# Pooling and gated linear recurrence block with squared-ReLU MLP and gated embedding

A Trainium2 kernel in Tile, and a series of changes to it. Each change is traced through the code, then its result is given.

The kernel keeps the residual stream transposed in `h` (eight [128, 1024] slices of one tile) and runs the mixer, the MLP and the gated embedding one after another. TensorE forms each weight product from high and low parts that ScalarE, VectorE and GpSimd split off, while `weights()` fetches and splits the next weight block one step ahead. The MLP uses a seven-product block scheme: sixteen up steps (`up_first`, then fifteen `up_pair` calls) accumulate into `T[0]`/`T[1]` or `T[2]`/`T[3]` by parity and store squared activations to DRAM as `ACT`. Four down chunks then reload them as `X`, turn the four blocks into sums and differences, split the operands into a ring of `A` tiles through `prepare`, and add seven products into `H`. Tile accesses in program order give the dependencies from which the semaphores are generated, and pools opened and closed by `space` and `leave` reuse the same SBUF bytes.

## The reference

~~~python
import jax, jax.numpy as jnp
from jax import lax
import numpy as np
D_MODEL = 1024
BATCH = 1
SEQ = 1024
DEPTH = 1
D_MIX = D_MODEL
D_POOL = D_MIX // 2
D_LRU = D_MIX - D_POOL
POOL_WINDOWS = (2, 4, 8, 16)
N_POOL_GROUPS = len(POOL_WINDOWS)
POOL_GROUP_WIDTH = D_POOL // N_POOL_GROUPS
LRU_HEADS = 8
LRU_BLOCK = D_LRU // LRU_HEADS
CONV_WIDTH = 4
LRU_C = 8.0
D_FF = 4 * D_MODEL
PLE_DIM = 256
RMS_EPS = 1e-6
D_IN_PROJ = D_POOL + D_LRU + D_LRU
kernel_name = "hybrid_pool_rglru_block"
def rms_norm(x, g):
    xf = x.astype(jnp.float32)
    y = xf * lax.rsqrt(jnp.mean(xf * xf, axis=-1, keepdims=True) + RMS_EPS)
    return (y * g.astype(jnp.float32)).astype(x.dtype)
def multiscale_pool_mixer(u, pool_w, pool_b, pool_scale):
    B, S, _ = u.shape
    ug = u.reshape(B, S, N_POOL_GROUPS, POOL_GROUP_WIDTH).astype(jnp.float32)
    csum = jnp.cumsum(ug, axis=1)
    t = jnp.arange(S)
    outs = []
    for g, w in enumerate(POOL_WINDOWS):
        c = csum[:, :, g]
        c_lag = jnp.pad(c, ((0, 0), (w, 0), (0, 0)))[:, :S]
        count = jnp.minimum(t + 1, w).astype(jnp.float32)
        outs.append((c - c_lag) / count[None, :, None] - ug[:, :, g])
    d = jnp.stack(outs, axis=2).astype(u.dtype)
    y = jnp.einsum('bsgc,gcd->bsgd', d, pool_w) + pool_b
    return y.reshape(B, S, D_POOL) * pool_scale
def causal_depthwise_conv(u, w, b):
    S = u.shape[1]
    upad = jnp.pad(u, ((0, 0), (CONV_WIDTH - 1, 0), (0, 0)))
    y = b
    for k in range(CONV_WIDTH):
        y = y + upad[:, k:k + S] * w[k]
    return y
def _linear_recurrence_combine(c1, c2):
    a1, b1 = c1
    a2, b2 = c2
    return a1 * a2, a2 * b1 + b2
def rg_lru(u, gate_a_w, gate_a_b, gate_x_w, gate_x_b, lru_L):
    B, S, W = u.shape
    uh = u.reshape(B, S, LRU_HEADS, LRU_BLOCK)
    r = jax.nn.sigmoid(jnp.einsum('bshi,hij->bshj', uh, gate_a_w) + gate_a_b).reshape(B, S, W)
    i = jax.nn.sigmoid(jnp.einsum('bshi,hij->bshj', uh, gate_x_w) + gate_x_b).reshape(B, S, W)
    log_a = LRU_C * r.astype(jnp.float32) * jax.nn.log_sigmoid(lru_L.astype(jnp.float32))
    a = jnp.exp(log_a)
    mult = jnp.sqrt(-jnp.expm1(2.0 * log_a))
    is_first = (jnp.arange(S) == 0)[None, :, None]
    mult = jnp.where(is_first, 1.0, mult)
    b = mult * (i * u).astype(jnp.float32)
    _, h = lax.associative_scan(_linear_recurrence_combine, (a, b), axis=1)
    return h.astype(u.dtype)
def setup_inputs(seed: int = 0) -> dict:
    key = jax.random.key(seed)
    ks = jax.random.split(key, 24)
    f32 = jnp.float32
    nrm = lambda k, shape, scale: jax.random.normal(k, shape, f32) * scale
    gain = lambda k, shape: 1.0 + 0.05 * jax.random.normal(k, shape, f32)
    L = DEPTH
    rad = jnp.sqrt(jax.random.uniform(ks[12], (L, D_LRU), f32, 0.9 ** 2, 0.999 ** 2))
    lru_L = jnp.log(rad) - jnp.log1p(-rad)
    return {
        "x": jax.random.normal(ks[0], (BATCH, SEQ, D_MODEL), f32),
        "p": jax.random.normal(ks[1], (DEPTH, BATCH, SEQ, PLE_DIM), f32),
        "norm_mix_g": gain(ks[2], (L, D_MODEL)),
        "w_in": nrm(ks[3], (L, D_MODEL, D_IN_PROJ), D_MODEL ** -0.5),
        "pool_w": nrm(ks[4], (L, N_POOL_GROUPS, POOL_GROUP_WIDTH, POOL_GROUP_WIDTH), POOL_GROUP_WIDTH ** -0.5),
        "pool_b": nrm(ks[5], (L, N_POOL_GROUPS, POOL_GROUP_WIDTH), 0.01),
        "pool_scale": gain(ks[6], (L, D_POOL)),
        "conv_w": nrm(ks[7], (L, CONV_WIDTH, D_LRU), CONV_WIDTH ** -0.5),
        "conv_b": nrm(ks[8], (L, D_LRU), 0.01),
        "gate_a_w": nrm(ks[9], (L, LRU_HEADS, LRU_BLOCK, LRU_BLOCK), LRU_BLOCK ** -0.5),
        "gate_a_b": nrm(ks[10], (L, LRU_HEADS, LRU_BLOCK), 0.01),
        "gate_x_w": nrm(ks[11], (L, LRU_HEADS, LRU_BLOCK, LRU_BLOCK), LRU_BLOCK ** -0.5),
        "gate_x_b": nrm(ks[13], (L, LRU_HEADS, LRU_BLOCK), 0.01),
        "lru_L": lru_L,
        "w_out": nrm(ks[14], (L, D_MIX, D_MODEL), D_MIX ** -0.5),
        "norm_mlp_g": gain(ks[15], (L, D_MODEL)),
        "w_up": nrm(ks[16], (L, D_MODEL, D_FF), D_MODEL ** -0.5),
        "w_down": nrm(ks[17], (L, D_FF, D_MODEL), D_FF ** -0.5),
        "norm_ple_g": gain(ks[18], (L, D_MODEL)),
        "w_ple_gate": nrm(ks[19], (L, D_MODEL, D_MODEL), D_MODEL ** -0.5),
        "b_ple_gate": nrm(ks[20], (L, D_MODEL), 0.01),
        "w_ple_proj": nrm(ks[21], (L, PLE_DIM, D_MODEL), PLE_DIM ** -0.5),
        "norm_final_g": gain(ks[22], (D_MODEL,)),
    }
def reference(x, p, norm_mix_g, w_in, pool_w, pool_b, pool_scale, conv_w, conv_b,
              gate_a_w, gate_a_b, gate_x_w, gate_x_b, lru_L, w_out, norm_mlp_g,
              w_up, w_down, norm_ple_g, w_ple_gate, b_ple_gate, w_ple_proj, norm_final_g):
    h = x
    for l in range(DEPTH):
        z = rms_norm(h, norm_mix_g[l])
        proj = z @ w_in[l]
        u_pool = proj[..., :D_POOL]
        u_lru = proj[..., D_POOL:D_POOL + D_LRU]
        u_gate = proj[..., D_POOL + D_LRU:]
        y_pool = multiscale_pool_mixer(u_pool, pool_w[l], pool_b[l], pool_scale[l])
        xb = causal_depthwise_conv(u_lru, conv_w[l], conv_b[l])
        y_lru = rg_lru(xb, gate_a_w[l], gate_a_b[l], gate_x_w[l], gate_x_b[l], lru_L[l])
        y_lru = y_lru * jax.nn.gelu(u_gate)
        h = h + jnp.concatenate([y_pool, y_lru], axis=-1) @ w_out[l]
        z = rms_norm(h, norm_mlp_g[l])
        h = h + jnp.square(jax.nn.relu(z @ w_up[l])) @ w_down[l]
        z = rms_norm(h, norm_ple_g[l])
        gate = jax.nn.sigmoid(z @ w_ple_gate[l] + b_ple_gate[l])
        h = h + gate * (p[l] @ w_ple_proj[l])
    return rms_norm(h, norm_final_g)
_drawn_inputs = setup_inputs
def setup_inputs(seed=0):
    import zlib
    import numpy as np
    out = dict(_drawn_inputs(seed))
    spreads = {}
    factors = {'pool_b': 8.0,
     'conv_b': 6.399,
     'gate_a_b': 64.0,
     'gate_x_b': 64.0,
     'norm_ple_g': 23.814,
     'b_ple_gate': 200.0}
    for name, (base, spread) in spreads.items():
        noise = np.random.default_rng([zlib.crc32(name.encode()), seed]).standard_normal(out[name].shape)
        drawn = base * np.exp(spread * noise) if base else spread * noise
        out[name] = __import__('jax').numpy.asarray(drawn.astype(out[name].dtype))
    for name, factor in factors.items():
        out[name] = (out[name] * factor).astype(out[name].dtype)
    return out
~~~

## The kernel

This version passes the check below.

~~~python
from contextlib import ExitStack
import concourse.bass as bass
import concourse.tile as tile
from concourse import mybir
from concourse._compat import with_exitstack
F32 = mybir.dt.float32
F32R = mybir.dt.float32r
AF = mybir.ActivationFunctionType
ALU = mybir.AluOpType
P = 128
S = 1024
D = 1024
DFF = 4096
HALF = 512
EPS = 1e-6
WARM = 17
LATER = ((), (0, 1), (2, 3), (4, 5), (6, 7), (), ())
LAST_POOL = (3, 6)
GROUPS = (slice(0, 512), slice(512, 768), slice(768, 1024))
NT = D // P
ORDER = ((0, 1, 2, 3, 4, 5, 6, 7), (2, 3, 4, 5, 6, 7, 0, 1), (0, 1, 4, 5, 6, 7, 2, 3))
FETCH = ((0, 1, 2, 3), (0, 1), (2, 3))
NLRU = 4
NPOOL = 4
WINDOWS = (2, 4, 8, 16)
TAPS = 4
CHUNK = 8
NCHUNK = DFF // P // CHUNK
NPAIR = DFF // P // 2
PLE = 256
COLS = {}
_n = 0
for _name, _w in (
    ("g_mix", 8), ("g_mlp", 8), ("g_ple", 8), ("g_fin", 8), ("pool_b", 4), ("pool_s", 4),
    ("conv_w", 16), ("conv_b", 4), ("ga_b", 4), ("gx_b", 4), ("lru_l", 4), ("b_ple", 8),
):
    COLS[_name] = _n
    _n += _w
NVEC = _n
@with_exitstack
def block_kernel(
    ctx: ExitStack,
    tc: tile.TileContext,
    xT: bass.AP,
    pT: bass.AP,
    vec: bass.AP,
    w_lru: bass.AP,
    w_in: bass.AP,
    pool_w: bass.AP,
    gates: bass.AP,
    w_out: bass.AP,
    w_up: bass.AP,
    w_down: bass.AP,
    w_gate: bass.AP,
    w_proj: bass.AP,
    outT: bass.AP,
):
    nc = tc.nc
    pool = ctx.enter_context(tc.tile_pool(name="pool", bufs=1))
    wp = ctx.enter_context(tc.tile_pool(name="wp", bufs=2))
    pp = ctx.enter_context(tc.tile_pool(name="pp", bufs=2, space=bass.MemoryType.PSUM))
    pd = ctx.enter_context(tc.tile_pool(name="pd", bufs=4, space=bass.MemoryType.PSUM))
    def fixed(name, dt):
        return pool.tile([P, S], dt, name=name)
    h_all = pool.tile([P, NT, S], F32, name="h")
    H = [h_all[:, i] for i in range(NT)]
    T = [fixed(f"t{i}", F32) for i in range(6)]
    A = [(fixed(f"ah{i}", F32R), fixed(f"al{i}", F32R)) for i in range(NT)]
    spaces = {}
    def space(name, n, dt):
        spaces[name] = ExitStack()
        sb = spaces[name].enter_context(tc.tile_pool(name=name, bufs=1))
        return [sb.tile([P, S], dt, name=f"{name}{i}") for i in range(n)]
    def leave(name):
        spaces.pop(name).close()
    def pairs(tiles):
        return list(zip(tiles[::2], tiles[1::2]))
    R = fixed("rstd", F32)
    HL = pool.tile([P, 4, HALF], F32R, name="hl")
    dram = ctx.enter_context(tc.tile_pool(name="act", bufs=1, space=bass.MemoryType.DRAM))
    ACT = [
        [[dram.tile([P, S], F32, name=f"act{c}_{ij}_{tp}") for tp in range(2)] for ij in range(4)]
        for c in range(NCHUNK)
    ]
    B = pairs(space("y", 12, F32R)) + pairs(space("y2", 4, F32R))
    def bank(name):
        return pd.tile([P, HALF], F32, tag="pd", name=name)
    def banks(name):
        return pp.tile([P, S], F32, tag="pp", name=name)
    HALVES = FIRST, SECOND = slice(0, HALF), slice(HALF, S)
    turn = []
    def psum(name, one=False):
        turn.append(name)
        if one or len(turn) % 2 == 1:
            return [(slice(0, S), banks(name))]
        return [(hs, bank(f"{name}_{hs.start}")) for hs in HALVES]
    def f32(ap):
        return ap.bitcast(F32)
    def col(name, i):
        c = COLS[name] + i
        return vecs[:, c : c + 1]
    def split(src, hi, lo, g=None, eng=None):
        if g is None:
            nc.scalar.activation(hi, src, AF.Copy)
            (eng or nc.vector).tensor_tensor(lo, src, f32(hi), ALU.subtract)
        else:
            nc.scalar.activation(hi, src, AF.Identity, scale=g)
            nc.vector.scalar_tensor_tensor(lo, src, g, f32(hi), ALU.mult, ALU.subtract)
    def raw_tile(name):
        return wp.tile([P, S], F32, tag="raw", name=f"{name}_raw")
    def weight_tiles(name):
        return [wp.tile([P, S], F32R, tag=f"w{x}", name=f"{name}_{x}") for x in ("hi", "lo")]
    def load_weights(src, name, width=S, eng=None):
        raw = raw_tile(name)[:, :width]
        hi, lo = (t[:, :width] for t in weight_tiles(name))
        nc.sync.dma_start(raw, src)
        split(raw, hi, lo, eng=eng)
        return hi, lo
    def split_weights(name, *srcs):
        hi, lo = weight_tiles(name)
        n = 0
        for src in srcs:
            w = src.shape[-1]
            split(src, hi[:, n : n + w], lo[:, n : n + w])
            n += w
        return [(hi[:, hs], lo[:, hs]) for hs in HALVES]
    def gp(op, to, x, y):
        nc.gpsimd.tensor_tensor(to, x, y, op)
    up_raw, up_spare = {}, []
    def load_up(m):
        if m >= NPAIR:
            return
        up_raw[m] = [raw_tile(f"wu{m}_{i}") for i in range(2)] if m % 2 == 0 else up_spare[:2]
        for i, hs in enumerate((slice(0, S), slice(S, 2 * S))):
            nc.sync.dma_start(up_raw[m][i], w_up[m][:, hs])
    def up_blocks(m):
        a, b = up_raw[m]
        return a, b, a[:, FIRST], a[:, SECOND], b[:, FIRST], b[:, SECOND]
    def up_step(m, step):
        name = f"wu{m}_{step}"
        if m == 0:
            if step == 0:
                load_up(0)
            a, b, a11, a12, a21, a22 = up_blocks(0)
            s1, s2 = (R[:, hs] for hs in HALVES)
            if step == 0:
                gp(ALU.add, s1, a21, a22)
                gp(ALU.subtract, s2, s1, a11)
                gp(ALU.subtract, a21, a11, a21)
                return split_weights(name, s2, a21)
            if step == 1:
                w = split_weights(name, a22, s1)
                load_up(1)
                return w
            if step == 2:
                w = split_weights(name, a)
                gp(ALU.subtract, a12, a12, s2)
                return w
            return split_weights(name, a12)
        a, b, a11, a12, a21, a22 = up_blocks(m)
        s1 = T[5][:, HALVES[m % 2]]
        if step == 0:
            w = split_weights(name, a)
            gp(ALU.add, s1, a21, a22)
            gp(ALU.subtract, a21, a11, a21)
            return w
        if step == 1:
            gp(ALU.subtract, a11, s1, a11)
            gp(ALU.subtract, a12, a12, a11)
            w = split_weights(name, a)
            load_up(m + 1)
            return w
        return split_weights(name, b if step == 2 else s1)
    W, X = {}, {}
    TYPES = ("P1", "P2", "P6", "P7", "P4", "P5", "P3")
    def load_w(c, ij):
        if c < NCHUNK:
            for qp in range(2):
                load_w_part(c, ij, qp)
    def load_w_part(c, ij, qp):
        if c < NCHUNK:
            nc.sync.dma_start(W[ij, qp], w_down[c, ij, qp])
    def load_x_part(c, ij, tp):
        if c < NCHUNK:
            nc.sync.dma_start(X[ij, tp], ACT[c][ij][tp])
    def down_step(c, kind, qp):
        name = f"wd{c}_{kind}_{qp}"
        w11, w12, w21, w22 = (W[ij, qp] for ij in range(4))
        s1 = T[4 + qp]
        if kind == "P1":
            return split_weights(name, w11)
        if kind == "P2":
            w = split_weights(name, w12)
            gp(ALU.add, s1, w21, w22)
            gp(ALU.subtract, w21, w11, w21)
            gp(ALU.subtract, w11, s1, w11)
            gp(ALU.subtract, w12, w12, w11)
            return w
        src, ij = {"P6": (w11, 0), "P7": (w21, 2), "P4": (w22, 3), "P5": (s1, None), "P3": (w12, 1)}[kind]
        w = split_weights(name, src)
        if ij is not None:
            load_w_part(c + 1, ij, qp)
        return w
    todo = [(load_weights, w_lru[k * P : (k + 1) * P, :], f"wl{k}", 3 * P) for k in range(NT)]
    todo += [(load_weights, w_in[i], f"wi{i}", S, nc.gpsimd if i < 3 else None) for i in range(9)]
    todo += [(load_weights, w_out[o], f"wo{o}") for o in range(NT)]
    todo += [(up_step, m, step) for m in range(NPAIR) for step in range(4)]
    todo += [
        (down_step, c, kind, qp) for c in range(NCHUNK) for kind in TYPES for qp in range(2)
    ]
    for g, os in enumerate(FETCH):
        todo += [
            (load_weights, w_gate[o], f"wg{g}_{o}", S, nc.gpsimd if g else None) for o in os
        ]
    todo.reverse()
    asked = []
    def ask():
        if todo:
            fn, *args = todo.pop()
            asked.append(fn(*args))
    def weights():
        ask()
        return asked.pop(0)
    def small_weights(name, raw):
        hi, lo = HL[:, 2], HL[:, 3]
        split(raw, hi, lo)
        return hi, lo
    def mm(parts, whi, wlo, zhi, zlo, first, last):
        outs = [
            (slice(hs.start + n, hs.start + min(n + HALF, w)), ps[:, n : min(n + HALF, w)])
            for hs, ps in parts
            for w in (hs.stop - hs.start,)
            for n in range(0, w, HALF)
        ]
        for w, z in ((whi, zhi), (whi, zlo), (wlo, zhi)):
            for hs, ps in outs:
                nc.tensor.matmul(
                    ps, w, z[:, hs],
                    start=first and z is zhi and w is whi,
                    stop=last and w is wlo,
                )
    def kblk(t, k):
        return t[:, k * P : (k + 1) * P]
    vecs = pool.tile([P, NVEC], F32, name="vecs")
    nc.scalar.dma_start(vecs, vec)
    ones_f = pool.tile([P, P], F32, name="ones_f")
    nc.gpsimd.memset(ones_f, 1.0)
    ones = pool.tile([P, P], F32R, name="ones")
    nc.vector.tensor_copy(ones, ones_f)
    eps = pool.tile([P, 1], F32, name="eps")
    nc.scalar.activation(eps, ones_f[:, :1], AF.Copy, scale=EPS)
    recip_t = pool.tile([P, 16], F32, name="recip_t")
    for i in range(16):
        nc.gpsimd.memset(recip_t[:, i : i + 1], float(i + 1))
    nc.vector.reciprocal(recip_t, recip_t)
    class Norm:
        def __init__(self, name, acc, tmp, eng=None):
            self.name, self.acc, self.tmp = name, acc, tmp
            self.eng = eng or nc.vector
            self.n = {}
        def add(self, t, hs=slice(0, S)):
            n = self.n.get(hs.start, 0)
            if n == 0:
                nc.scalar.activation(self.acc[:, hs], t[:, hs], AF.Square)
            else:
                sq = self.tmp[n % len(self.tmp)][:, hs]
                nc.scalar.activation(sq, t[:, hs], AF.Square)
                self.eng.tensor_tensor(self.acc[:, hs], self.acc[:, hs], sq, ALU.add)
            self.n[hs.start] = n + 1
        def sums(self, halves=HALVES):
            parts = []
            for hs in halves:
                n = hs.stop - hs.start
                j = (hs.start // HALF) % 2
                hi, lo = HL[:, 2 * j, :n], HL[:, 2 * j + 1, :n]
                o = bank(f"{self.name}_ps{hs.start}")[:, :n]
                nc.vector.tensor_copy(hi, self.acc[:, hs])
                nc.vector.tensor_tensor(lo, self.acc[:, hs], f32(hi), ALU.subtract)
                nc.tensor.matmul(o, ones, hi, start=True, stop=False)
                nc.tensor.matmul(o, ones, lo, start=False, stop=True)
                parts.append((hs, o))
            return parts
        def sums_of(self, hs, squares):
            o = bank(f"{self.name}_ps{hs.start}")[:, : hs.stop - hs.start]
            for n, sq in enumerate(squares):
                nc.tensor.matmul(o, ones_f, sq, start=n == 0, stop=n == len(squares) - 1)
            return [(hs, o)]
        def rstd(self, out, parts=None):
            for hs, o in parts or self.sums():
                nc.scalar.activation(out[:, hs], o, AF.Sqrt, bias=eps, scale=1.0 / D)
                nc.vector.reciprocal(out[:, hs], out[:, hs])
    norm = Norm("n0", T[0], T[1:3], nc.gpsimd)
    ps_l = [psum(f"ps_l{o}") for o in range(3)]
    for _ in range(WARM):
        nc.tensor.matmul(ps_l[2][0][1][:, :P], ones, ones, start=True, stop=True)
    for k in range(NT):
        for hs in HALVES if k == 0 else (slice(0, S),):
            nc.sync.dma_start(H[k][:, hs], xT[k * P : (k + 1) * P, hs])
            split(H[k][:, hs], A[k][0][:, hs], A[k][1][:, hs], col("g_mix", k))
            if hs.start == 0:
                if k == 0:
                    ask()
                elif k == 1:
                    ask()
                whi, wlo = weights() if k else asked.pop(0)
        norm.add(H[k])
        if k == NT - 1:
            norm.rstd(R)
        for o in range(3):
            mm(ps_l[o], kblk(whi, o), kblk(wlo, o), *A[k], k == 0, k == NT - 1)
    nc.gpsimd.memset(T[5], 0.0)
    rv = T[5].rearrange("p (n a t c) -> p n a t c", n=2, a=2, t=2)
    for pair in range(2):
        for a in range(2):
            for par in range(2):
                r = slice(64 * par, 64 * par + 64)
                nc.sync.dma_start(rv[r, pair, a, :, r], gates[pair, a, par])
    sp = pool.tile([P, 8, NLRU], F32, name="sp")
    c0 = COLS["lru_l"]
    lv = vecs[:, c0 : c0 + NLRU]
    neg, e, s, s2, poly, cpos, cneg = (sp[:, i] for i in range(7))
    nc.vector.tensor_scalar_mul(neg, lv, -1.0)
    nc.vector.tensor_tensor(e, lv, neg, ALU.max)
    nc.scalar.activation(e, e, AF.Exp, scale=-1.0)
    nc.vector.tensor_scalar_add(s, e, 2.0)
    nc.vector.reciprocal(s, s)
    nc.vector.tensor_tensor(s, s, e, ALU.mult)
    nc.vector.tensor_tensor(s2, s, s, ALU.mult)
    nc.vector.memset(poly, 1.0 / 19)
    for n in range(8, -1, -1):
        nc.vector.tensor_tensor(poly, poly, s2, ALU.mult)
        nc.vector.tensor_scalar_add(poly, poly, 1.0 / (2 * n + 1))
    nc.vector.tensor_tensor(poly, poly, s, ALU.mult)
    nc.vector.tensor_scalar(neg, neg, 0.0, 8.0, ALU.max, ALU.mult)
    nc.vector.scalar_tensor_tensor(cpos, poly, 16.0, neg, ALU.mult, ALU.add)
    nc.vector.tensor_scalar_mul(cneg, cpos, -1.0)
    def project(i):
        whi, wlo = weights()
        ps = psum(f"ps_i{i}")
        for k in range(NT):
            mm(ps, kblk(whi, k), kblk(wlo, k), *A[k], k == 0, k == NT - 1)
        return ps
    def normed(dst, parts):
        for hs, ps in parts:
            nc.vector.tensor_tensor(dst[:, hs], ps, R[:, hs], ALU.mult)
    def conv(o, ps):
        u, xb = (H[6], T[4])[o % 2], H[o]
        normed(u, ps)
        nc.scalar.activation(
            xb, u, AF.Identity, bias=col("conv_b", o), scale=col("conv_w", 4 * o + TAPS - 1)
        )
        for j in range(1, TAPS):
            nc.vector.scalar_tensor_tensor(
                xb[:, j:], u[:, : S - j], col("conv_w", 4 * o + TAPS - 1 - j), xb[:, j:],
                ALU.mult, ALU.add,
            )
        split(xb, *B[4 + o])
    LSETS = ((H[4], H[5], H[6]), (H[7], T[3], T[4]))
    gate_w, mix_w = {}, {}
    def ask_gates(pair):
        gate_w[pair] = small_weights(f"gw{pair}", T[5][:, pair * HALF : (pair + 1) * HALF])
    def ask_mix():
        raw = wp.tile([P, S], F32, tag="raw", name="pw_raw")[:, :HALF]
        nc.sync.dma_start(raw, pool_w)
        mix_w[0] = small_weights("pw", raw)
    def lru_gates(pair):
        hi, lo = gate_w[pair]
        for t in range(2):
            o = 2 * pair + t
            ct, rt, _ = LSETS[t]
            for a, (dst, b) in enumerate(((rt, "ga_b"), (ct, "gx_b"))):
                ps = psum(f"ps_g{a}{o}")
                mm(ps, kblk(hi, 2 * a + t), kblk(lo, 2 * a + t), *B[4 + o], True, True)
                for hs, part in ps:
                    nc.scalar.activation(dst[:, hs], part, AF.Sigmoid, bias=col(b, o))
            nc.gpsimd.tensor_tensor(H[o], H[o], ct, ALU.mult)
    def lru_scan(pair):
        for t in range(2):
            o = 2 * pair + t
            a, r, m = LSETS[t]
            nc.scalar.activation(a, r, AF.Exp, scale=cneg[:, o : o + 1])
            nc.scalar.activation(r, r, AF.Tanh, scale=cpos[:, o : o + 1])
            nc.scalar.activation(m, a, AF.Square)
            nc.vector.scalar_tensor_tensor(m, m, 1.0, r, ALU.add, ALU.mult)
        for t in range(2):
            o = 2 * pair + t
            a, r, m = LSETS[t]
            nc.scalar.activation(m, m, AF.Sqrt)
            nc.vector.memset(m[:, 0:1], 1.0)
            nc.vector.tensor_tensor(m, m, H[o], ALU.mult)
            nc.vector.tensor_tensor_scan(H[o], a, m, 0.0, ALU.mult, ALU.add)
    def gate_out(o, ps):
        g = (T[0], T[1], T[5])[o % 3]
        normed(g, ps)
        nc.scalar.activation(g, g, AF.Gelu_apprx_tanh)
        nc.vector.tensor_tensor(g, g, H[o], ALU.mult)
        split(g, *B[4 + o])
    def pool_windows(g, ps):
        w = WINDOWS[g]
        u, *st = T[:3]
        normed(u, ps)
        cur, step, n = u, 1, 0
        while step < w:
            nxt = st[n % 2]
            nc.gpsimd.tensor_tensor(nxt[:, step:], cur[:, step:], cur[:, : S - step], ALU.add)
            nc.vector.tensor_copy(nxt[:, :step], cur[:, :step])
            cur, step, n = nxt, 2 * step, n + 1
        nc.vector.tensor_tensor(cur[:, : w - 1], cur[:, : w - 1], recip_t[:, : w - 1], ALU.mult)
        nc.vector.tensor_tensor(cur[:, : w - 1], cur[:, : w - 1], u[:, : w - 1], ALU.subtract)
        nc.vector.scalar_tensor_tensor(
            cur[:, w - 1 :], cur[:, w - 1 :], 1.0 / w, u[:, w - 1 :], ALU.mult, ALU.subtract
        )
        split(cur, *B[g])
    def pool_mix(pair):
        whi, wlo = mix_w[0]
        for t in range(2):
            g = 2 * pair + t
            ps = psum(f"ps_p{g}")
            mm(ps, kblk(whi, g), kblk(wlo, g), *B[g], True, True)
            for hs, part in ps:
                nc.vector.tensor_scalar(
                    T[5][:, hs], part, col("pool_b", g), col("pool_s", g), ALU.add, ALU.mult
                )
            split(T[5], *B[g])
    conv(0, ps_l[0])
    conv(1, ps_l[1])
    ask_gates(0)
    conv(2, ps_l[2])
    conv(3, project(0))
    pool_windows(0, project(1))
    lru_gates(0)
    ask_gates(1)
    pool_windows(1, project(2))
    lru_scan(0)
    ps = project(3)
    lru_gates(1)
    ask_mix()
    pool_windows(2, ps)
    ps = project(4)
    pool_mix(0)
    pool_windows(3, ps)
    gate_out(0, project(5))
    lru_scan(1)
    gate_out(1, project(6))
    pool_mix(1)
    gate_out(2, project(7))
    gate_out(3, project(8))
    norm = Norm("n1", T[4], T[5:])
    for o in range(NT):
        whi, wlo = weights()
        nc.sync.dma_start(H[o], xT[o * P : (o + 1) * P, :])
        ps = psum(f"ps_o{o}")
        for k in range(NT):
            mm(ps, kblk(whi, k), kblk(wlo, k), *B[k], k == 0, k == NT - 1)
        for hs, part in ps:
            nc.vector.tensor_tensor(H[o][:, hs], H[o][:, hs], part, ALU.add)
        norm.add(H[o])
        z = T[o % 2]
        nc.scalar.activation(z, H[o], AF.Identity, scale=col("g_mlp", o))
        if o % 2 == 1:
            z11, z12, z21, z22 = (T[i][:, hs] for i in range(2) for hs in HALVES)
            t2, t3, t4, t1 = (T[i][:, hs] for i in (2, 3) for hs in HALVES)
            for to, x, y in ((t1, z12, z11), (t2, z22, t1), (t3, z22, z12), (t4, z21, t2)):
                nc.vector.tensor_tensor(to, x, y, ALU.subtract)
            split(T[2], *A[o // 2])
            split(T[3], *A[4 + o // 2])
    def half(pair, i):
        return pair[0][:, HALVES[i]], pair[1][:, HALVES[i]]
    def up_operand(kind, t):
        if kind in ("P6", "P7"):
            return half(A[t], int(kind == "P7"))
        if kind in ("P4", "P5"):
            return half(A[4 + t], int(kind == "P5"))
        if kind in ("P1", "P2"):
            return half(B[t], int(kind == "P2"))
        return half(B[4 + t // 2], t % 2)
    def mlp_bank(name):
        turn.append(name)
        return banks(name)[:, :HALF] if len(turn) % 3 == 0 else bank(name)
    def product(ps, w, operand, ts=range(4)):
        (whi, wlo) = w
        for t in ts:
            zhi, zlo = operand(t)
            mm([(FIRST, ps)], kblk(whi, t), kblk(wlo, t), zhi, zlo, t == 0, t == 3)
    def add(to, x, y=None, eng=None):
        (eng or nc.vector).tensor_tensor(to, to if y is None else y, x, ALU.add)
    def up_sums(m):
        c1, c2 = T[2 * (m % 2)], T[2 * (m % 2) + 1]
        c11, c12, c21, c22 = (c[:, hs] for c in (c1, c2) for hs in HALVES)
        return c1, c2, c11, c12, c21, c22, T[4 if m else 5][:, HALVES[m % 2]]
    def finish_up(m, c1, c2):
        c, t = divmod(m, 4)
        for i, x in enumerate((c1, c2)):
            nc.vector.scalar_tensor_tensor(x, x, 0.0, R, ALU.max, ALU.mult)
            nc.scalar.activation(x, x, AF.Square)
            for j, hs in enumerate(HALVES):
                nc.sync.dma_start(ACT[c][2 * i + j][t // 2][:, HALVES[t % 2]], x[:, hs])
    def copy(to, x):
        nc.scalar.activation(to, x, AF.Copy)
    leave("y2")
    up_spare += space("wu", 4, F32)
    for o in range(0, NT, 2):
        t = o // 2
        for i in range(2):
            split(H[o + i][:, FIRST], *half(B[t], i), col("g_mlp", o + i))
    for o in range(1, NT, 2):
        t = o // 2
        split(H[o][:, SECOND], *half(B[4 + t // 2], t % 2), col("g_mlp", o))
    def up_first():
        c1, c2, c11, c12, c21, c22, s = up_sums(0)
        ps = {}
        ws = {}
        for kinds in (("P6", "P7"), ("P4", "P5")):
            for kind, w in zip(kinds, weights()):
                ws[kind] = w
                ps[kind] = mlp_bank(f"ps_{kind}_u0")
                product(ps[kind], w, lambda t, kind=kind: up_operand(kind, t), range(3))
        for kind in ("P6", "P7", "P4", "P5"):
            product(ps[kind], ws[kind], lambda t, kind=kind: up_operand(kind, t), range(3, 4))
        copy(s, ps["P6"])
        add(c22, ps["P7"], s)
        add(c21, ps["P4"], c22)
        add(c22, ps["P5"])
        add(c12, ps["P5"], s)
        norm.rstd(R)
        ws["P1"], ws["P2"] = weights()
        ws["P3"], _ = weights()
        for kind in ("P1", "P2", "P3"):
            x = ps[kind] = mlp_bank(f"ps_{kind}_u0")
            product(x, ws[kind], lambda t, kind=kind: up_operand(kind, t))
            if kind == "P1":
                copy(c11, x)
                for to in (c12, c21, c22):
                    add(to, x)
            else:
                add(c11 if kind == "P2" else c12, x)
        finish_up(0, c1, c2)
    def up_pair(m):
        c1, c2, c11, c12, c21, c22, s = up_sums(m)
        def of(kind, w):
            ps = mlp_bank(f"ps_{kind}_u{m}")
            product(ps, w, lambda t: up_operand(kind, t))
            return ps
        wa, wb = weights()
        copy(s, of("P1", wa))
        add(c11, of("P2", wb), s)
        wa, wb = weights()
        copy(c12, of("P3", wb))
        add(s, of("P6", wa))
        wa, wb = weights()
        if m == NPAIR - 1:
            open_down()
        add(c22, of("P7", wa), s)
        if m == NPAIR - 1:
            prepare(0)
            prepare(1)
        add(c21, of("P4", wb), c22)
        wa, _ = weights()
        p5 = of("P5", wa)
        add(c22, p5)
        add(c12, p5)
        add(c12, s, eng=nc.gpsimd)
        finish_up(m, c1, c2)
        if m == NPAIR - 1:
            for tp in range(2):
                sums(tp)
    NOPS = NCHUNK * len(TYPES)
    def ring(n):
        i = n % 3 if n < NOPS - len(TYPES) else n % 2
        return A[2 * i : 2 * i + 2]
    ring_of = [(n % 3 if n < NOPS - len(TYPES) else (n - NOPS + len(TYPES)) % 2) for n in range(NOPS)]
    ready = [0]
    def open_down():
        leave("wu")
        leave("y")
        tiles = space("wd", 16, F32)
        for i in range(4):
            for j in range(2):
                W[i, j] = tiles[2 * i + j]
                X[i, j] = tiles[8 + 2 * i + j]
        for j in range(2):
            load_x_part(0, 0, j)
            load_w_part(0, 0, j)
        for i, l in ((2, 1), (1, 2), (3, 3)):
            for j in range(2):
                load_x_part(0, i, j)
                load_w_part(0, l, j)
    def sums(tp):
        x11, x12, x21, x22 = (X[ij, tp] for ij in range(4))
        t1 = T[2 + tp]
        gp(ALU.subtract, t1, x12, x11)
        gp(ALU.subtract, x11, x22, t1)
        gp(ALU.subtract, x12, x22, x12)
        gp(ALU.subtract, x21, x21, x11)
    def prepare(n):
        assert n == ready[0]
        ready[0] += 1
        c, kind = n // len(TYPES), TYPES[n % len(TYPES)]
        for tp in range(2):
            x11, x12, x21, x22 = (X[ij, tp] for ij in range(4))
            t1 = T[2 + tp]
            src, ij = {
                "P1": (x11, None), "P2": (x21, None), "P6": (x11, 0), "P7": (x12, 1),
                "P4": (x21, 2), "P5": (t1, None), "P3": (x22, 3),
            }[kind]
            split(src, *A[2 * ring_of[n] + tp])
            if kind == "P2" and n > 1:
                sums(tp)
            if ij is not None:
                load_x_part(c + 1, ij, tp)
    def prepare_ahead(n):
        while ready[0] < NOPS and ready[0] <= n + 2 and ring_of[ready[0]] not in ring_of[n : ready[0]]:
            prepare(ready[0])
    def z3(k, hs):
        pair = A[4 + k // 2] if hs.start < HALF else A[k // 2]
        n = (k % 2) * HALF + hs.start % HALF
        return [x[:, n : n + hs.stop - hs.start] for x in pair]
    def ple_in(o, hs, norm):
        split(H[o][:, hs], *z3(o, hs), col("g_ple", o))
        norm.add(H[o], hs)
    def down(n):
        c, kind = divmod(n, len(TYPES))
        kind = TYPES[kind]
        last = c == NCHUNK - 1
        def operand(t):
            return half(A[2 * ring_of[n] + t // 2], t % 2)
        for q in range(NT // 2):
            if q % 2 == 0:
                ws = weights()
            if q == int(not last):
                prepare_ahead(n)
            if q == 2 and n == NOPS - 1:
                open_ple()
            d1, d2 = 2 * q, 2 * q + 1
            c11, c12, c21, c22 = (H[d][:, hs] for d in (d1, d2) for hs in HALVES)
            u = T[q // 2][:, HALVES[q % 2]]
            x = mlp_bank(f"ps_{kind}_d{c}_{q}")
            product(x, ws[q % 2], operand)
            if kind == "P1":
                copy(u, x)
                add(c11, x)
            elif kind == "P2":
                add(c11, x)
                if last:
                    ple_in(d1, FIRST, norm2)
            elif kind == "P6":
                add(u, x)
                add(c12, u, eng=nc.gpsimd)
            elif kind == "P7":
                add(u, x)
                add(c21, u, eng=nc.gpsimd)
                add(c22, u, eng=nc.gpsimd)
            elif kind == "P4":
                add(c21, x)
                if last:
                    ple_in(d2, FIRST, norm2)
            elif kind == "P5":
                add(c12, x)
                add(c22, x)
            else:
                add(c12, x)
        if last and kind == "P5":
            norm2.rstd(R, norm2.sums((FIRST,)))
    def open_ple():
        leave("wd")
        B[:] = pairs(space("ple", 16, F32R))
        ple_operands()
    ple = []
    def ple_operands():
        for k, (rp, rw) in enumerate(((T[4], T[5]), (T[3], T[4]))):
            nc.sync.dma_start(rp, pT[k * P : (k + 1) * P, :])
            split(rp, *B[k])
            nc.sync.dma_start(rw, w_proj[k * P : (k + 1) * P, :])
            split(rw, *B[2 + k])
            ple.append((*B[k], *B[2 + k]))
    up_first()
    for m in range(1, NPAIR):
        up_pair(m)
    norm2 = Norm("n2", X[0, 0], [X[0, 1]])
    for n in range(NOPS):
        down(n)
    norm2 = Norm("n2b", T[0], T[1:3])
    fin = Norm("n3", T[0], T[1:3])
    rfin = T[5]
    gate_p, held, squares = {}, [], [T[0][:, GROUPS[-1]]]
    root = pool.tile([P, 1], F32, name="root")
    def ple_psum(g, hs, o):
        turn.append(o)
        if len(turn) % 2 == 1:
            ps = banks(f"ps_e{g}_{o}")
            pair = ps[:, :HALF], ps[:, HALF:]
        else:
            pair = bank(f"ps_e{g}_{o}"), bank(f"ps_j{g}_{o}")
        return [x[:, : hs.stop - hs.start] for x in pair]
    def ple_gate(g, hs, o, pg):
        if o in FETCH[g]:
            gate_p[o] = weights()
        whi, wlo = gate_p[o]
        for k in range(NT):
            zhi, zlo = z3(k, hs)
            mm([(slice(0, hs.stop - hs.start), pg)], kblk(whi, k), kblk(wlo, k), zhi, zlo, k == 0, k == NT - 1)
    def ple_proj(hs, o, pj):
        for k, (hi, lo, wh, wl) in enumerate(ple):
            mm([(hs, pj)], kblk(wh, o), kblk(wl, o), hi, lo, k == 0, k == len(ple) - 1)
    def ple_out(hs, o, pg, pj, add=True, last=False):
        t = T[3 + o % 2][:, : hs.stop - hs.start]
        hv = H[o][:, hs]
        nc.vector.tensor_tensor(t, pg, R[:, hs], ALU.mult)
        nc.scalar.activation(t, t, AF.Sigmoid, bias=col("b_ple", o))
        if last:
            nc.scalar.activation(root, t[:, :1], AF.Sqrt)
        e = T[3 + (o + last) % 2][:, : hs.stop - hs.start]
        nc.vector.tensor_tensor(e, t, pj, ALU.mult)
        nc.vector.tensor_tensor(hv, hv, e, ALU.add)
        if add:
            fin.add(H[o], hs)
    out_v = outT.rearrange("(o p) s -> p o s", p=P)
    def store(os, hs):
        nc.sync.dma_start(out_v[:, os, hs], h_all[:, os, hs])
    def finish(hs):
        fin.rstd(rfin, fin.sums((hs,)))
        for o in range(NT):
            hv = H[o][:, hs]
            nc.vector.scalar_tensor_tensor(hv, hv, col("g_fin", o), rfin[:, hs], ALU.mult, ALU.mult)
            if o % 4 == 3:
                store(slice(o - 3, o + 1), hs)
    def finish_last(hs, tiles, end, squares):
        fin.rstd(rfin, fin.sums_of(hs, squares))
        for n, o in enumerate(tiles):
            hv = H[o][:, hs]
            eng = nc.gpsimd if n in LAST_POOL else nc.vector
            eng.tensor_tensor(hv, hv, rfin[:, hs], ALU.mult)
            if n % 2 == 1:
                store(slice(o - 1, o + 1), hs)
        hv = H[end][:, hs]
        nc.vector.scalar_tensor_tensor(hv, hv, col("g_fin", end), rfin[:, hs], ALU.mult, ALU.mult)
        store(slice(end - 1, end + 1), hs)
    for g, hs in enumerate(GROUPS):
        for n, o in enumerate(ORDER[g]):
            pg, pj = ple_psum(g, hs, o)
            if g == 0 and n < 2:
                ple_gate(g, hs, o, pg)
                held.append((o, pg, pj))
                if n == 0:
                    continue
                for o, pg, pj in held:
                    ple_proj(hs, o, pj)
                for o, pg, pj in held:
                    ple_out(hs, o, pg, pj)
            else:
                ple_proj(hs, o, pj)
                ple_gate(g, hs, o, pg)
            if g == 0 and 1 <= n < 5:
                raw = wp.tile([P, S], F32, tag="raw", name=f"wg0_{n + 3}_raw")
                nc.sync.dma_start(raw, w_gate[n + 3])
                split(raw, *B[n + 3], eng=nc.gpsimd)
                gate_p[n + 3] = B[n + 3]
            end = g == len(GROUPS) - 1
            if g > 0 or n > 1:
                ple_out(hs, o, pg, pj, not end or n < 6, end and n == NT - 1)
            if g == 0 and n > 0:
                for o in LATER[n - 1]:
                    ple_in(o, SECOND, norm2)
                if n == NT - 2:
                    norm2.rstd(R, norm2.sums((SECOND,)))
            if end:
                hv = H[o][:, hs]
                if n >= 6:
                    sq = T[1 + n % 2][:, hs]
                    nc.scalar.activation(sq, hv, AF.Square)
                    squares.append(sq)
                if n < NT - 1:
                    nc.scalar.activation(hv, hv, AF.Identity, scale=col("g_fin", o))
            if g > 0 and n == 2:
                finish(GROUPS[g - 1])
    finish_last(GROUPS[-1], ORDER[-1][:-1], ORDER[-1][-1], squares)
    leave("ple")
def kernel(
    x, p, norm_mix_g, w_in, pool_w, pool_b, pool_scale, conv_w, conv_b,
    gate_a_w, gate_a_b, gate_x_w, gate_x_b, lru_L, w_out, norm_mlp_g,
    w_up, w_down, norm_ple_g, w_ple_gate, b_ple_gate, w_ple_proj, norm_final_g,
):
    import numpy as np
    import concourse.bacc as bacc
    from concourse.bass_utils import run_bass_kernel_spmd
    def c(a):
        return np.ascontiguousarray(a)
    def cols(a):
        return np.asarray(a).reshape(-1, P).T
    def tiles(w):
        w = np.asarray(w)
        return c(w.reshape(w.shape[0] // P, P, w.shape[1] // P, P).transpose(2, 1, 0, 3)).reshape(
            w.shape[1] // P, P, w.shape[0]
        )
    wi = np.asarray(w_in)[0]
    first = wi[:, 512 : 512 + 3 * P]
    rest = np.concatenate([wi[:, 512 + 3 * P : 1024], wi[:, :512], wi[:, 1024:]], axis=1)
    conv = np.asarray(conv_w)[0].reshape(TAPS, NLRU, P).transpose(2, 1, 0).reshape(P, NLRU * TAPS)
    vec = np.concatenate(
        [
            cols(norm_mix_g), cols(norm_mlp_g), cols(norm_ple_g), cols(norm_final_g), cols(pool_b),
            cols(pool_scale), conv, cols(conv_b), cols(gate_a_b), cols(gate_x_b), cols(lru_L),
            cols(b_ple_gate),
        ],
        axis=1,
    )
    gates = np.stack([np.asarray(g)[0].reshape(2, 2, 2, 64, 64) for g in (gate_a_w, gate_x_w)])
    gates = gates.transpose(1, 0, 3, 4, 2, 5)
    wu = np.asarray(w_up)[0].reshape(NT // 2, 2, P, NPAIR, 2, P).transpose(3, 2, 4, 1, 0, 5)
    wd = np.asarray(w_down)[0].reshape(NCHUNK, CHUNK // 2, 2, P, 2, 2, 2, P)
    wd = wd.transpose(0, 6, 2, 4, 3, 5, 1, 7)
    ins = {
        "xT": c(np.asarray(x)[0].T),
        "pT": c(np.asarray(p)[0, 0].T),
        "vec": c(vec),
        "w_lru": c(first),
        "w_in": tiles(rest),
        "pool_w": c(np.asarray(pool_w)[0].transpose(1, 0, 2)).reshape(P, NPOOL * P),
        "gates": c(gates),
        "w_out": tiles(np.asarray(w_out)[0]),
        "w_up": c(wu).reshape(NPAIR, P, 2 * D),
        "w_down": c(wd).reshape(NCHUNK, 4, 2, P, S),
        "w_gate": tiles(np.asarray(w_ple_gate)[0]),
        "w_proj": c(np.asarray(w_ple_proj)[0]),
    }
    nc = bacc.Bacc("TRN2", target_bir_lowering=False, num_devices=1, dynamic_dma_scratch_size=2048)
    args = [
        nc.dram_tensor(f"in_{n}", a.shape, mybir.dt.from_np(a.dtype), kind="ExternalInput").ap()
        for n, a in ins.items()
    ]
    args.append(nc.dram_tensor("outT", (D, S), F32, kind="ExternalOutput").ap())
    with tile.TileContext(nc) as tc:
        block_kernel(tc, *args)
    r = run_bass_kernel_spmd(nc, [{f"in_{n}": a for n, a in ins.items()}], core_ids=[0])
    return c(r.results[0]["outT"].T)[None]
~~~

## The check

Each version is built for the chip and then run in the instruction-level simulator with its race detector on. The run must end, and the outputs must be finite and agree with the reference within bounds. A version can fail by a data race (a PSUM bank conflict among them), a semaphore race, a deadlock, NaN or inf, wrong values, a read of memory that it has not written, or a refusal by the build. The simulator fills memory that was never written with NaN and refuses most reads of bytes that still belong to an earlier tile. Tile gives a tile its slot at its first write; tiles of one tag take their slots in the order in which the code first writes them, while other ready work may be reordered; a deadlock over slots is found when the kernel is built.

## Change 1, to the kernel above

~~~diff
--- before.py
+++ after.py
@@ -67,9 +67,9 @@
     T = [fixed(f"t{i}", F32) for i in range(6)]
     A = [(fixed(f"ah{i}", F32R), fixed(f"al{i}", F32R)) for i in range(NT)]
     spaces = {}
-    def space(name, n, dt):
+    def space(name, n, dt, side="left"):
         spaces[name] = ExitStack()
-        sb = spaces[name].enter_context(tc.tile_pool(name=name, bufs=1))
+        sb = spaces[name].enter_context(tc.tile_pool(name=name, bufs=1, side=side))
         return [sb.tile([P, S], dt, name=f"{name}{i}") for i in range(n)]
     def leave(name):
         spaces.pop(name).close()
@@ -82,7 +82,7 @@
         [[dram.tile([P, S], F32, name=f"act{c}_{ij}_{tp}") for tp in range(2)] for ij in range(4)]
         for c in range(NCHUNK)
     ]
-    B = pairs(space("y", 12, F32R)) + pairs(space("y2", 4, F32R))
+    B = pairs(space("y", 12, F32R)) + pairs(space("y2", 4, F32R, "right"))
     def bank(name):
         return pd.tile([P, HALF], F32, tag="pd", name=name)
     def banks(name):
~~~

The change gives `space` a `side` argument and opens the `y2` pool on the right side of SBUF, while the other pools stay on the left. Two things are to be checked: whether the left and right pools fit in SBUF together at every point, and whether tiles of `wu` and `wd` that land on bytes `y2` held are written only after the last accesses to the `y2` tiles.

Per partition the left side holds `pool` (`h` 32, `T` 24, `A` 64, `rstd` 4, `hl` 8 KiB, about 1.5 KiB of small tiles), `wp` (24) and `y` (48): 205.5 KiB. `y2` adds 16 on the right, 221.5 in all. The Trainium skill's page "SBUF — State Buffer" gives 224 KiB active, and `dynamic_dma_scratch_size=2048` takes 2. `wu` (16) opens only after `leave("y2")`, and `wd` and `ple` (64 each) only after `wu` and `y` are gone, so 221.5 is never exceeded.

`wu` now begins about 0.5 KiB below the old `y2` bytes and straddles its tiles. `y2` is `B[6]` and `B[7]`; the last readers are the `w_out` matmuls with `k` 6 and 7, because the up stage stops at `B[5]`. `load_up(1)` first writes `wu`, asked for by the first `weights()` in `up_first`; `open_down` writes `wd` later still. A tile's release depends on all its accessors, so these DMAs wait for those matmuls whatever the offset.

Verdict: it passes the check.

Result: the version passed the check.

## Change 2, to the kernel above

~~~diff
--- before.py
+++ after.py
@@ -604,8 +604,11 @@
                 "P4": (x21, 2), "P5": (t1, None), "P3": (x22, 3),
             }[kind]
             split(src, *A[2 * ring_of[n] + tp])
-            if kind == "P2" and n > 1:
-                sums(tp)
+            if kind == "P2":
+                gp(ALU.subtract, t1, x12, x11)
+                gp(ALU.subtract, x11, x22, t1)
+                gp(ALU.subtract, x12, x22, x12)
+                gp(ALU.subtract, x21, x21, x11)
             if ij is not None:
                 load_x_part(c + 1, ij, tp)
     def prepare_ahead(n):
~~~

The change makes `prepare` issue the four operand subtractions itself at every `P2`, the first included, and leaves the call of `sums` in the last `up_pair`. Two things are to be checked: whether the `X` tiles of each chunk go through these subtractions exactly once, and whether `T[2]` and `T[3]` are free of live `c1` and `c2` values when `prepare(1)` writes `t1`.

`prepare(1)` is called inside `up_pair(15)` and now subtracts right after splitting `x21`. Call the loaded blocks of chunk 0 a, b, c, d: `x11` becomes d - b + a and `x12` becomes d - b. The same `up_pair` still ends with `sums(tp)` for both `tp`. The second pass makes `t1` equal to -a, `x11` equal to d + a and `x12` equal to b, and it reduces `x21` twice. `prepare(2)` runs only in `down(0)`, after both passes, so chunk 0's `P6`, `P7`, `P4` and `P5` all split wrong operands. Chunks 1 to 3 get one pass.

`up_sums(15)` puts `c1` and `c2` in `T[2]` and `T[3]`, since 15 is odd. When `prepare(1)` writes `t1 = T[2 + tp]`, `c11` holds P1 + P2, `c12` holds P3 and `c22` holds P1 + P6 + P7. All are lost before `add(c21, of("P4", wb), c22)` and `finish_up`. This fault is met first, because `prepare(1)` precedes the `sums` calls. Both leave finite but wrong sums in `H`.

Verdict: it gives wrong values.

Result: the version gave wrong values.

~~~text
output 0 (1, 1024, 1024): relative error 7.225e-01 (under 2e-2 is asked for); farthest at (0, 639, 279): -1.7421932220458984 for 2.969575881958008
~~~

## Change 3, to the kernel above

~~~diff
--- before.py
+++ after.py
@@ -124,6 +124,8 @@
             split(src, hi[:, n : n + w], lo[:, n : n + w])
             n += w
         return [(hi[:, hs], lo[:, hs]) for hs in HALVES]
+    def dv(op, to, x, y):
+        nc.vector.tensor_tensor(to, x, y, op)
     def gp(op, to, x, y):
         nc.gpsimd.tensor_tensor(to, x, y, op)
     up_raw, up_spare = {}, []
@@ -535,6 +537,7 @@
             else:
                 add(c11 if kind == "P2" else c12, x)
         finish_up(0, c1, c2)
+    done = []
     def up_pair(m):
         c1, c2, c11, c12, c21, c22, s = up_sums(m)
         def of(kind, w):
@@ -544,6 +547,8 @@
         wa, wb = weights()
         copy(s, of("P1", wa))
         add(c11, of("P2", wb), s)
+        if done:
+            finish_up(*done.pop())
         wa, wb = weights()
         copy(c12, of("P3", wb))
         add(s, of("P6", wa))
@@ -560,10 +565,9 @@
         add(c22, p5)
         add(c12, p5)
         add(c12, s, eng=nc.gpsimd)
-        finish_up(m, c1, c2)
+        done.append((m, c1, c2))
         if m == NPAIR - 1:
-            for tp in range(2):
-                sums(tp)
+            finish_up(*done.pop())
     NOPS = NCHUNK * len(TYPES)
     def ring(n):
         i = n % 3 if n < NOPS - len(TYPES) else n % 2
@@ -581,17 +585,22 @@
         for j in range(2):
             load_x_part(0, 0, j)
             load_w_part(0, 0, j)
-        for i, l in ((2, 1), (1, 2), (3, 3)):
-            for j in range(2):
-                load_x_part(0, i, j)
-                load_w_part(0, l, j)
-    def sums(tp):
+        for j in range(2):
+            load_x_part(0, 2, j)
+            load_w_part(0, 1, j)
+        for j in range(2):
+            load_x_part(0, 1, j)
+            load_x_part(0, 3, j)
+        for j in range(2):
+            load_w_part(0, 2, j)
+            load_w_part(0, 3, j)
+    def sums(tp, op=gp):
         x11, x12, x21, x22 = (X[ij, tp] for ij in range(4))
-        t1 = T[2 + tp]
-        gp(ALU.subtract, t1, x12, x11)
-        gp(ALU.subtract, x11, x22, t1)
-        gp(ALU.subtract, x12, x22, x12)
-        gp(ALU.subtract, x21, x21, x11)
+        op(ALU.subtract, x12, x22, x12)
+        op(ALU.add, x11, x12, x11)
+        op(ALU.subtract, x21, x21, x11)
+    def sums_t1(tp):
+        gp(ALU.subtract, T[2 + tp], X[3, tp], X[0, tp])
     def prepare(n):
         assert n == ready[0]
         ready[0] += 1
@@ -604,8 +613,9 @@
                 "P4": (x21, 2), "P5": (t1, None), "P3": (x22, 3),
             }[kind]
             split(src, *A[2 * ring_of[n] + tp])
-            if kind == "P2" and n > 1:
+            if kind == "P2" and c:
                 sums(tp)
+                sums_t1(tp)
             if ij is not None:
                 load_x_part(c + 1, ij, tp)
     def prepare_ahead(n):
@@ -627,7 +637,14 @@
         for q in range(NT // 2):
             if q % 2 == 0:
                 ws = weights()
-            if q == int(not last):
+            if n == 0:
+                if q > 1:
+                    sums(q - 2, dv)
+            elif n == 1 and q == 0:
+                sums_t1(0)
+                sums_t1(1)
+                prepare_ahead(0)
+            elif q == int(not last):
                 prepare_ahead(n)
             if q == 2 and n == NOPS - 1:
                 open_ple()
~~~

The change defers the `finish_up` of `up_pair` 1 to 14 into the next `up_pair`, reorders the first down loads, and splits the operand sums into `sums` and `sums_t1`, with the first chunk's issued inside `down`. Two things are to be checked: whether `c1` and `c2` stay intact in `T` until their deferred `finish_up`, and whether `X[3, tp]` and `X[0, tp]` hold `x22` and the updated `x11` at each `sums_t1`.

`up_sums(m)` returns `T[0]`, `T[1]` for even `m` and `T[2]`, `T[3]` for odd. `up_pair(m + 1)` writes the other pair and at most halves of `T[4]` and `T[5]`, and it pops `finish_up(m)` after its P2 add; the set is next written in `up_pair(m + 2)`. Pair 15 finishes at its own end. `prepare(1)` has `c` equal to 0, so it runs no sums and leaves `T[2]` and `T[3]` alone. `c1` and `c2` stay intact.

`open_down` still loads all eight `X` and eight `W` tiles. `prepare(0)` and `prepare(1)` split `x11` and `x21`; then `down(0)` calls `sums(0, dv)` at `q` 2 and `sums(1, dv)` at `q` 3. These give x12' = x22 - x12, x11' = x12' + x11 and x21' = x21 - x11'. In `down(1)` at `q` 0, both `sums_t1` calls compute x22 - x11' = x12 - x11 before `prepare_ahead(0)` runs `prepare(2)`, whose `load_x_part` replaces `X[0, tp]`. `X[3, tp]` is replaced only at `P3`. Later chunks run both calls back to back in `prepare`. Every operand has its intended value.

Verdict: it passes the check.

Result: the version passed the check.

## Change 4, on top of change 3

~~~diff
--- before.py
+++ after.py
@@ -565,9 +565,10 @@
         add(c22, p5)
         add(c12, p5)
         add(c12, s, eng=nc.gpsimd)
-        done.append((m, c1, c2))
+        finish_up(m, c1, c2)
         if m == NPAIR - 1:
-            finish_up(*done.pop())
+            for tp in range(2):
+                sums(tp)
     NOPS = NCHUNK * len(TYPES)
     def ring(n):
         i = n % 3 if n < NOPS - len(TYPES) else n % 2
@@ -637,14 +638,7 @@
         for q in range(NT // 2):
             if q % 2 == 0:
                 ws = weights()
-            if n == 0:
-                if q > 1:
-                    sums(q - 2, dv)
-            elif n == 1 and q == 0:
-                sums_t1(0)
-                sums_t1(1)
-                prepare_ahead(0)
-            elif q == int(not last):
+            if q == int(not last):
                 prepare_ahead(n)
             if q == 2 and n == NOPS - 1:
                 open_ple()
~~~

The change calls `finish_up` directly again, moves the first chunk's `sums` back to the end of the last `up_pair`, and drops the special branches for `n == 0` and `n == 1` in `down`. Two things are to be checked: whether the first chunk's `X` tiles pass through `sums` once, after `prepare(1)`, and whether `T[2]` and `T[3]` hold `x12 - x11` when its `P5` operand is split.

`prepare(0)` and `prepare(1)` run inside `up_pair(15)` and split the loaded `x11` and `x21`. In `prepare(1)` the guard `if kind == "P2" and c:` sees `c` equal to 0 and issues nothing. After `finish_up(15, ...)`, `sums(tp)` runs once for each `tp`, and `prepare(2)` follows in `down(0)`. So chunk 0 goes through `sums` exactly once, after both splits, and `x11`, `x12` and `x21` become correct.

In the version it starts from, `sums` has three operations and writes no `T` tile; `x12 - x11` comes only from `sums_t1`. Its one remaining call stands under the same `and c` guard, so it runs for chunks 1 to 3 alone. `T[2]` and `T[3]` are `c1` and `c2` of pair 15, and `finish_up` leaves the squared activations there. The down stage puts `u` in `T[0]`, `T[1]` and `s1` in `T[4]`, `T[5]`, so nothing replaces them before `P5`. `prepare(5)` splits those activations as the `P5` operand, and `down(5)` adds the product to `c12` and `c22` of all eight `H` tiles, which makes tokens 512 to 1023 wrong.

Verdict: it gives wrong values.

Result: the version gave wrong values.

~~~text
output 0 (1, 1024, 1024): relative error 3.759e-01 (under 2e-2 is asked for); farthest at (0, 888, 486): -0.8265684843063354 for 2.409517526626587
~~~

## Change 5, to the kernel above

~~~diff
--- before.py
+++ after.py
@@ -561,9 +561,6 @@
         add(c12, p5)
         add(c12, s, eng=nc.gpsimd)
         finish_up(m, c1, c2)
-        if m == NPAIR - 1:
-            for tp in range(2):
-                sums(tp)
     NOPS = NCHUNK * len(TYPES)
     def ring(n):
         i = n % 3 if n < NOPS - len(TYPES) else n % 2
@@ -604,8 +601,11 @@
                 "P4": (x21, 2), "P5": (t1, None), "P3": (x22, 3),
             }[kind]
             split(src, *A[2 * ring_of[n] + tp])
-            if kind == "P2" and n > 1:
-                sums(tp)
+            if kind == "P2":
+                gp(ALU.subtract, t1, x12, x11)
+                gp(ALU.subtract, x11, x22, t1)
+                gp(ALU.subtract, x12, x22, x12)
+                gp(ALU.subtract, x21, x21, x11)
             if ij is not None:
                 load_x_part(c + 1, ij, tp)
     def prepare_ahead(n):
~~~

The change removes the `sums` calls from the end of the last `up_pair` and issues the same four subtractions inside `prepare` at every `P2`. Two things are to be checked: whether `T[2]` and `T[3]` hold no value the last `up_pair` still needs when `prepare(1)` writes `t1`, and whether `prepare(0)` and `prepare(1)` split `x11` and `x21` before the subtractions overwrite them.

`up_sums(15)` takes `c1` and `c2` from `T[2]` and `T[3]`, because 15 is odd. The last `up_pair` calls `prepare(0)` and `prepare(1)` after `add(c22, of("P7", wa), s)`. There `c11` holds P1 + P2, `c12` holds P3 and `c22` holds P1 + P6 + P7, with `finish_up` still to come. `prepare(1)` is a `P2`, so it now writes `t1 = T[2 + tp]` over all 1024 columns, for `tp` 0 and 1. The next line, `add(c21, of("P4", wb), c22)`, adds P4 to a half of the new `t1`. `finish_up` then stores squares formed from these overwritten tiles as pair 15's activations in `ACT[3]`. It also leaves those squares in `T[2]` and `T[3]`, so chunk 0's `P5` operand is no longer `x12 - x11` when `prepare(5)` splits it.

The splits themselves are in order. `prepare(0)` splits `x11` for both `tp` before `prepare(1)` starts, and `prepare(1)` splits each `x21` before its subtractions. The accumulators overwritten at the first place make the output wrong.

Verdict: it gives wrong values.

Result: the version gave wrong values.

~~~text
output 0 (1, 1024, 1024): relative error 7.901e-01 (under 2e-2 is asked for); farthest at (0, 685, 75): -2.265310764312744 for 2.718259572982788
~~~

## Change 6, on top of change 3

~~~diff
--- before.py
+++ after.py
@@ -124,8 +124,6 @@
             split(src, hi[:, n : n + w], lo[:, n : n + w])
             n += w
         return [(hi[:, hs], lo[:, hs]) for hs in HALVES]
-    def dv(op, to, x, y):
-        nc.vector.tensor_tensor(to, x, y, op)
     def gp(op, to, x, y):
         nc.gpsimd.tensor_tensor(to, x, y, op)
     up_raw, up_spare = {}, []
@@ -537,7 +535,6 @@
             else:
                 add(c11 if kind == "P2" else c12, x)
         finish_up(0, c1, c2)
-    done = []
     def up_pair(m):
         c1, c2, c11, c12, c21, c22, s = up_sums(m)
         def of(kind, w):
@@ -547,8 +544,6 @@
         wa, wb = weights()
         copy(s, of("P1", wa))
         add(c11, of("P2", wb), s)
-        if done:
-            finish_up(*done.pop())
         wa, wb = weights()
         copy(c12, of("P3", wb))
         add(s, of("P6", wa))
@@ -565,9 +560,10 @@
         add(c22, p5)
         add(c12, p5)
         add(c12, s, eng=nc.gpsimd)
-        done.append((m, c1, c2))
+        finish_up(m, c1, c2)
         if m == NPAIR - 1:
-            finish_up(*done.pop())
+            for tp in range(2):
+                sums(tp)
     NOPS = NCHUNK * len(TYPES)
     def ring(n):
         i = n % 3 if n < NOPS - len(TYPES) else n % 2
@@ -613,9 +609,8 @@
                 "P4": (x21, 2), "P5": (t1, None), "P3": (x22, 3),
             }[kind]
             split(src, *A[2 * ring_of[n] + tp])
-            if kind == "P2" and c:
+            if kind == "P2" and n > 1:
                 sums(tp)
-                sums_t1(tp)
             if ij is not None:
                 load_x_part(c + 1, ij, tp)
     def prepare_ahead(n):
@@ -637,14 +632,7 @@
         for q in range(NT // 2):
             if q % 2 == 0:
                 ws = weights()
-            if n == 0:
-                if q > 1:
-                    sums(q - 2, dv)
-            elif n == 1 and q == 0:
-                sums_t1(0)
-                sums_t1(1)
-                prepare_ahead(0)
-            elif q == int(not last):
+            if q == int(not last):
                 prepare_ahead(n)
             if q == 2 and n == NOPS - 1:
                 open_ple()
~~~

The change restores the direct `finish_up`, the `sums` calls at the end of the last `up_pair` and the plain `prepare_ahead` schedule, while keeping the three-operation `sums` and the reordered loads. Two things are to be checked: whether `T[2 + tp]` holds `x12 - x11` whenever `prepare` splits `t1` for `P5`, and whether `sums` runs once per chunk, after the `P1` and `P2` splits.

The `sums` kept from the version it starts from has three operations: it updates `x12`, `x11` and `x21` and writes no `T` tile. Only `sums_t1` writes `X[3, tp]` minus `X[0, tp]` into `T[2 + tp]`. The diff deletes its calls in `down` and in `prepare`, so the function stays defined and is never called. `T[2]` and `T[3]` were last written as `c1` and `c2` of pair 15, whose `finish_up` leaves squared activations there. In the down stage `u` lives in `T[0]`, `T[1]` and `s1` in `T[4]`, `T[5]`, so those activations remain. `prepare` of steps 5, 12, 19 and 26 splits them as `t1`, and `P5` adds the product to `c12` and `c22` in all four chunks.

`sums` itself is placed well. For chunk 0 it runs at the end of `up_pair(15)`, after `prepare(0)` and `prepare(1)`; the guard `n > 1` skips step 1 and admits steps 8, 15 and 22, each after its split of `x21`. The `P5` products alone leave tokens 512 to 1023 wrong.

Verdict: it gives wrong values.

Result: the version gave wrong values.

~~~text
output 0 (1, 1024, 1024): relative error 6.017e-01 (under 2e-2 is asked for); farthest at (0, 643, 828): 2.170365333557129 for -2.4239797592163086
~~~
